# A change to a kernel

A Trainium2 kernel in Tile for eight cores. Each change is traced through the code before it is run; then its result is given, and at the end why.

## The inputs

From the reference program:

~~~python
D_MODEL = 1024
BATCH = 1
SEQ = 512
DEPTH = 1
HEAD_DIM = 64
MEM_LEN = 256
GRID_W = 64
NA_HEADS = D_MODEL // (2 * HEAD_DIM)
NA_WIN_ROWS = 8
NA_WIN_COLS = 16
DIL_PAIRS = ((128, 1), (512, 4), (2048, 16))
DIL_GROUPS = len(DIL_PAIRS)
DIL_HEADS_PER_GROUP = D_MODEL // (4 * HEAD_DIM)
DIL_HEADS = DIL_GROUPS * DIL_HEADS_PER_GROUP
DIL_BLOCK = 128
MEM_HEADS = 4
T5_BUCKETS = 32
T5_MAX_DIST = 1024
N_GROUPS = 4
EXPERTS_PER_GROUP = 8
N_EXPERTS = N_GROUPS * EXPERTS_PER_GROUP
TOP_K = 2
D_EXPERT = D_MODEL // 2
MOE_BLOCK = 256
EPS = 1e-6
NEG_INF = -1e30
NA_W = NA_HEADS * HEAD_DIM
DIL_W = DIL_HEADS * HEAD_DIM
DIL_OUT_W = DIL_HEADS_PER_GROUP * HEAD_DIM
MEM_W = MEM_HEADS * HEAD_DIM
IN_COLS = 3 * NA_W + 3 * DIL_W + MEM_W
MIX_W = NA_W + DIL_OUT_W + MEM_W
IN_SPLITS = (NA_W, 2 * NA_W, 3 * NA_W, 3 * NA_W + DIL_W, 3 * NA_W + 2 * DIL_W, 3 * NA_W + 3 * DIL_W)
kernel_name = 'hybrid_natten_dilated_memory_hmoe_encoder'
_drawn_inputs = setup_float32
def setup_float32(seed: int = 0) -> dict:
    key = jax.random.key(0)
    ks = jax.random.split(key, 18)
    f32 = jnp.float32
    def nrm(k, shape, sc):
        return jax.random.normal(k, shape, f32) * sc
    L = DEPTH
    return {
        'x': nrm(ks[0], (BATCH, SEQ, D_MODEL), 1.0),
        'mem': nrm(ks[1], (BATCH, MEM_LEN, D_MODEL), 1.0),
        'g_mix': 1.0 + nrm(ks[2], (L, D_MODEL), 0.02),
        'w_in': nrm(ks[3], (L, D_MODEL, IN_COLS), D_MODEL ** -0.5),
        'qk_gain': 1.0 + nrm(ks[4], (L, 3, 2, HEAD_DIM), 0.02),
        'na_rpb': nrm(ks[5], (L, NA_HEADS, 2 * NA_WIN_ROWS - 1, 2 * NA_WIN_COLS - 1), 0.1),
        't5_table': nrm(ks[6], (T5_BUCKETS, DIL_HEADS), 0.1),
        'g_mem': 1.0 + nrm(ks[7], (L, D_MODEL), 0.02),
        'w_mem_kv': nrm(ks[8], (L, D_MODEL, 2 * MEM_W), D_MODEL ** -0.5),
        'w_out': nrm(ks[9], (L, MIX_W, D_MODEL), MIX_W ** -0.5),
        'g_ffn': 1.0 + nrm(ks[10], (L, D_MODEL), 0.02),
        'w_r1': nrm(ks[11], (L, D_MODEL, N_GROUPS), D_MODEL ** -0.5),
        'b_r1': nrm(ks[12], (L, N_GROUPS), 0.01),
        'w_r2': nrm(ks[13], (L, D_MODEL, N_EXPERTS), D_MODEL ** -0.5),
        'b_r2': nrm(ks[14], (L, N_EXPERTS), 0.01),
        'w1': nrm(ks[15], (L, N_EXPERTS, D_MODEL, D_EXPERT), D_MODEL ** -0.5),
        'w3': nrm(ks[16], (L, N_EXPERTS, D_MODEL, D_EXPERT), D_MODEL ** -0.5),
        'w2': nrm(ks[17], (L, N_EXPERTS, D_EXPERT, D_MODEL), D_EXPERT ** -0.5),
    }
def setup_float32(seed=0):
    import zlib
    import numpy as np
    out = dict(_drawn_inputs(seed))
    spreads = {}
    factors = {'g_mix': 3.76,
     'qk_gain': 4.464,
     'na_rpb': 2.933,
     't5_table': 3.163,
     'g_mem': 8.0,
     'b_r1': 23.648,
     'b_r2': 31.448,
     'g_ffn': 8.0}
    for name, (base, spread) in spreads.items():
        noise = np.random.default_rng([zlib.crc32(name.encode()), seed]).standard_normal(out[name].shape)
        drawn = base * np.exp(spread * noise) if base else spread * noise
        out[name] = jnp.asarray(drawn.astype(out[name].dtype))
    for name, factor in factors.items():
        out[name] = (out[name] * factor).astype(out[name].dtype)
    return out
def setup_inputs():
    return {k: jnp.asarray(v).astype(jnp.bfloat16) for k, v in setup_float32(0).items()}
~~~

## The kernel

This version passes the check below. Parts that the changes do not touch are left out, as marked.

~~~python
import math
import ml_dtypes
import numpy as np
from concourse import bass, mybir
F32 = mybir.dt.float32
BF = mybir.dt.bfloat16
F16 = mybir.dt.float16
I32 = mybir.dt.int32
SYNC = mybir.DependencyInfo(mybir.DependencyClass.Sync, mybir.DependencyReason.DATA)
AF = mybir.ActivationFunctionType
OP = mybir.AluOpType
AX = mybir.AxisListType
AP = bass.AP
EPS = 1e-6
NEG = -1e30
GROUPS = [list(range(8))]
ALL = ("core_a", "core_b", "hbm")
def input_shard_spec():
    return {
        "w1": (None, ALL, None, None),
        "w3": (None, ALL, None, None),
        "w2": (None, ALL, None, None),
    }
def t5_bucket(rel):
    rel = np.asarray(rel)
    n = np.abs(rel)
    upper = (rel > 0).astype(np.int64) * 16
    nf = np.maximum(n, 1).astype(np.float32)
    large = 8 + (np.log(nf / np.float32(8)) / np.float32(math.log(1024 / 8)) * np.float32(8)).astype(np.int64)
    return upper + np.where(n < 8, n, np.minimum(large, 15))
def bias_onehots():
    oh = np.zeros((2, 33, 8, 256), np.float32)
    n = np.arange(-127, 128)
    for s in range(2):
        deltas = [-1, 0, 1] + ([1, 2, 3] if s == 0 else [-3, -2, -1])
        vecs = [(4 * n + dl, 64, 1) for dl in deltas] + [(4 * n, 256, 4), (4 * n, 1024, 16)]
        for v, (d, half, dil) in enumerate(vecs):
            ok = (np.abs(d) <= half) & (d % dil == 0)
            b = t5_bucket(d)
            idx = np.where(ok, b, 32)
            oh[s, idx, v, np.arange(255)] = 1.0
    return oh.reshape(2, 33, 2048)
def na_masks():
    i = np.arange(128)
    cc = 15 - i % 16
    m = np.zeros((128, 3, 2, 4, 8, 4), np.float32)
    j = np.arange(16)
    def window(c, kc):
        c0 = np.clip(c - 8, 0, 48)
        return np.where((kc[None, :] >= c0[:, None]) & (kc[None, :] < c0[:, None] + 16), 0.0, NEG)
    edge = np.where(j < 8, 56 + j, j - 8)
    for v, (c, ka, kb) in enumerate(((cc, edge, 8 + j), (16 + cc, 8 + j, 24 + j), (48 + cc, 40 + j, edge))):
        m[:, v, 0] = window(c, ka).reshape(128, 4, 1, 4)
        m[:, v, 1] = window(c, kb).reshape(128, 4, 1, 4)
    return m.reshape(128, 768)
def consts():
    eye = np.eye(128, dtype=np.float32)
    tri = (np.arange(128)[:, None] <= np.arange(128)[None, :]).astype(np.float32)
    i = np.arange(128)
    permd, permn = np.zeros((128, 128), np.float32), np.zeros((128, 128), np.float32)
    permd[127 - ((i % 8) * 16 + (i // 8 - 2) % 16), i] = 1.0
    permn[(7 - i // 4 % 8) * 16 + 15 - (4 * (i // 32) + i % 4), i] = 1.0
    iota = np.broadcast_to(np.arange(1, 65, dtype=np.float32), (128, 64))
    return np.concatenate([eye, permd, permn, tri, np.ones((128, 128), np.float32), iota, na_masks()], axis=1)
def kernel(tc, ins, outs):
    nc = tc.nc
    V, S, T, G, Y = nc.vector, nc.scalar, nc.tensor, nc.gpsimd, nc.sync
    bf16 = ml_dtypes.bfloat16
    c16_d = nc.inline_tensor(consts().astype(bf16), name="c16")
    sel = np.zeros((128, 4, 64), np.float32)
    for a in range(4):
        sel[np.arange(128), a, 16 * a + np.arange(128) % 16] = 1.0
    sel_d = nc.inline_tensor(sel.reshape(128, 256).astype(bf16), name="sel16")
    eye_d = nc.inline_tensor(np.eye(128, dtype=np.float32), name="eye32")
    oh_d = nc.inline_tensor(bias_onehots().astype(bf16), name="t5oh")
    ms_d = nc.dram_tensor("ms_scratch", [512], F32)
    tv_d = nc.dram_tensor("t5_scratch", [8 * 256], BF)
    rp_d = nc.dram_tensor("rpb_scratch", [512], BF)
    pid = Y.partition_id()
    s_y, j_y = pid % 2, pid // 2
    pid_g = G.partition_id()
    s_g, j_g = pid_g % 2, pid_g // 2
    pid_a = S.partition_id()
    s_a = pid_a % 2
    pid_t = T.partition_id()
    s_t = pid_t % 2
    x_in, mem_in, w_in, wm_in = ins["x"][0], ins["mem"][0], ins["w_in"][0], ins["w_mem_kv"][0]
    import contextlib
    with contextlib.ExitStack() as es:
        P1 = es.enter_context(tc.sbuf_pool(name="persist", bufs=1))
        PS = es.enter_context(tc.psum_pool(name="psS", bufs=3))
        PT = es.enter_context(tc.psum_pool(name="psT", bufs=2))
        def ps_s(shape, dt=F32, name="sbank"):
            return PS.tile(shape, dt, name=name, tag="S")
        def ps_t(shape, dt=F32, name="tbank"):
            return PT.tile(shape, dt, name=name, tag="T")
        E1s = contextlib.ExitStack()
        E1 = E1s.enter_context(tc.sbuf_pool(name="early", bufs=1))
        W = E1s.enter_context(tc.sbuf_pool(name="work", bufs=2))
        R1s = contextlib.ExitStack()
        R1 = R1s.enter_context(tc.sbuf_pool(name="proj", bufs=1, side="right"))
        w1s = P1.tile([128, 4, 8, 512], BF, name="w1s")
        w3s = P1.tile([128, 4, 8, 512], BF, name="w3s")
        wo = P1.tile([128, 3, 4, 1024], BF, name="wo")
        with tc.manual_schedule(engines={mybir.EngineType.PE, mybir.EngineType.Activation, mybir.EngineType.DVE, mybir.EngineType.Pool, mybir.EngineType.SP}):
            wz = P1.tile([128, 512], BF, name="wz")
            V.memset(wz[:], 0.0)
            tiny = P1.tile([128, 1], F32, name="tiny")
            def warm(n, after=None):
                wp = ps_t([64, 512])
                for i in range(n):
                    m = T.matmul(wp[:], lhsT=wz[:, 0:64], rhs=wz[:], start=True, stop=True)
                    if i == 0 and after is not None:
                        tc.add_manual_dep(m.ins, after.ins.name, SYNC, reason="keeps the clock up")
            S.activation(out=tiny[:], in_=wz[:, 0:1], func=AF.Exp)
            warm(9)
            c16 = P1.tile([128, 1472], BF, name="c16")
            x = R1.tile([128, 4, 1024], BF, name="x")
            wd = R1.tile([128, 8, 10, 64], BF, name="wd")
            wn = R1.tile([128, 8, 3, 64], BF, name="wn")
            mm = R1.tile([128, 2, 1024], BF, name="mm")
            wm = R1.tile([128, 8, 2, 64], BF, name="wm")
            eye = P1.tile([128, 128], F32, name="eye")
            gx = P1.tile([128, 8], BF, name="gx")
            gm = P1.tile([128, 8], BF, name="gm")
            gf = P1.tile([128, 8], BF, name="gf")
            gains = P1.tile([128, 6], BF, name="gains")
            S.dma_start(out=c16[:, 0:128], in_=c16_d[:, 0:128])
            S.dma_start(out=gx[:], in_=ins["g_mix"][0].rearrange("(p k) -> p k", k=8))
            S.dma_start(out=gm[:], in_=ins["g_mem"][0].rearrange("(p k) -> p k", k=8))
            for c2 in range(2):
                for p0, nx, off in ((16, 14, 0), (0, 2, 56)):
                    Y.dma_start(
                        out=x[p0:p0 + 8 * nx, 2 * c2:2 * c2 + 2, :],
                        in_=AP(x_in.tensor, x_in.offset + (off + 2 * c2) * 1024, [[4096, nx], [65536, 8], [1024, 2], [1, 1024]]),
                    )
            w_pk = w_in.rearrange("(p k) c -> p k c", k=8)
            gsrc = ins["qk_gain"][0].rearrange("a b d -> d (a b)")
            for n, k in enumerate((0, 4, 1, 5, 2, 6, 3, 7)):
                Y.dma_start(out=wd[:, k], in_=AP(w_pk.tensor, w_pk.offset + 1536 + 64 * j_y + 4096 * k, [[8 * 4096, 128], [256, 10], [1, 64]]))
# ... lines 141 to 148 left out
            for h in range(2):
                Y.dma_start(out=gains[64 * h:64 * h + 64, :], in_=gsrc)
            Y.dma_start(out=gf[:], in_=ins["g_ffn"][0].rearrange("(p k) -> p k", k=8))
            idb, permd, permn, tri, ones, iota = (c16[:, o:o + n] for o, n in ((0, 128), (128, 128), (256, 128), (384, 128), (512, 128), (640, 64)))
            namask = c16[:, 704:1472].rearrange("p (v h x r c) -> p v h x r c", v=3, h=2, x=4, r=8)
            wr = P1.tile([128, 8, 36], BF, name="wr")
            Y.dma_start(out=wr[:, :, 0:4], in_=ins["w_r1"][0].rearrange("(p k) n -> p k n", k=8))
            Y.dma_start(out=wr[:, :, 4:36], in_=ins["w_r2"][0].rearrange("(p k) n -> p k n", k=8))
            rb = P1.tile([64, 36], BF, name="rb")
            Y.dma_start(out=rb[:, 0:4], in_=ins["b_r1"][0:1, :].to_broadcast([64, 4]))
            Y.dma_start(out=rb[:, 4:36], in_=ins["b_r2"][0:1, :].to_broadcast([64, 32]))
            xr = P1.tile([64, 1024], BF, name="xr")
            for c in range(4):
                Y.dma_start(out=xr[16 * c:16 + 16 * c, :], in_=AP(x_in.tensor, x_in.offset + pid * 65536 + 1024 * c, [[4096, 16], [1, 1024]]))
            sel = P1.tile([128, 4, 64], BF, name="sel")
            Y.dma_start(out=sel[:], in_=sel_d.rearrange("p (a t) -> p a t", a=4))
            wo_in = ins["w_out"][0]
            chain = []
            def bulk(out, in_):
                d = Y.dma_start(out=out, in_=in_)
                if len(chain) >= 3:
                    tc.add_manual_dep(d.ins, chain[-3].ins.name, SYNC, reason="few in flight")
                chain.append(d)
            for k2 in range(2):
                bulk(wo[:, 0, 2 * k2:2 * k2 + 2], wo_in[0:512].rearrange("(q k) c -> q k c", k=4)[:, 2 * k2:2 * k2 + 2])
            for kind in range(2):
                for j in range(4):
                    bulk(wo[32 * j:32 * j + 32, 1 + kind].rearrange("p k c -> p (k c)"), AP(wo_in.tensor, wo_in.offset + 1024 * (512 + 256 * kind + 64 * j), [[0, 2], [4096, 16], [1, 4096]]))
            for e in range(4):
                for w_s, nm in ((w1s, "w1"), (w3s, "w3")):
                    for k2 in range(4):
                        if 8 * e + 4 * (nm == "w3") + k2 < 26:
                            bulk(w_s[:, e, 2 * k2:2 * k2 + 2], ins[nm][0][e].rearrange("(p k) f -> p k f", k=8)[:, 2 * k2:2 * k2 + 2])
            snd = P1.tile([64, 8, 3, 64], F16, name="snd")
            t5c = E1.tile([33, 3], BF, name="t5c")
            V.memset(t5c[:], NEG)
            rpz = E1.tile([1, 512], BF, name="rpz")
            V.memset(rpz[:], 0.0)
            toh = R1.tile([33, 2048], BF, name="toh")
            t5s = ins["t5_table"]
            G.dma_start(out=rpz[0:1, 8:473], in_=ins["na_rpb"][0][bass.ds(pid_g, 1)].rearrange("o r c -> o (r c)"))
            G.dma_start(out=toh[:], in_=oh_d[bass.ds(s_g, 1)].rearrange("o p c -> p (o c)"))
            G.dma_start(out=t5c[0:32, :], in_=AP(t5s.tensor if hasattr(t5s, "tensor") else t5s, j_g + 0, [[12, 32], [4, 3]]))
            gx32 = P1.tile([128, 8], F32, name="gx32")
            gm32 = P1.tile([128, 8], F32, name="gm32")
            gf32 = P1.tile([128, 8], F32, name="gf32")
            idh = P1.tile([128, 128], F16, name="idh")
# ... lines 196 to 200 left out
            ms = E1.tile([128, 4], F32, name="ms")
            msa = E1.tile([128, 10], F32, name="msa")
            def square_sum(eng, src, dst):
                junk = W.tile([128, 1024], BF, name="junk")
                if eng is S:
                    S.activation(out=junk[:], in_=src, func=AF.Square, accum_out=dst)
                else:
                    V.scalar_tensor_tensor(out=junk[:], in0=src, scalar=1.0, in1=src, op0=OP.mult, op1=OP.mult, accum_out=dst)
            square_sum(S, x[:, 0, :], ms[:, 0:1])
            square_sum(V, x[:, 1, :], ms[:, 1:2])
            xh = R1.tile([128, 8, 512], BF, name="xh")
            xl = R1.tile([128, 8, 512], BF, name="xl")
            xk = x[:].rearrange("a r (p k) -> a r k p", k=8)
            xts = [ps_s([128, 4, 512], BF) for _ in range(2)]
            for r2 in range(2):
                for k2 in range(2):
                    for r in (2 * r2, 2 * r2 + 1):
                        for k in range(4):
                            T.transpose(xts[k2][:, k, 128 * r:128 * r + 128], xk[:, r, 4 * k2 + k, :], idb)
            for kk in (0, 4, 1, 5, 2, 6, 3, 7):
                xhv, xlv = (z[:, kk, :].rearrange("p (n c) -> p c n", c=4) for z in (xh, xl))
                xtv = xts[kk // 4][:, kk % 4, :].rearrange("p (c n) -> p c n", c=4)
                S.activation(out=xhv, in_=xtv, func=AF.Copy, scale=gx32[:, kk:kk + 1])
                V.scalar_tensor_tensor(out=xlv, in0=xtv, scalar=gx32[:, kk:kk + 1], in1=xhv, op0=OP.mult, op1=OP.subtract)
            t5p = ps_t([128, 16])
            for v in range(8):
                for h in range(2):
                    T.matmul(t5p[:, 2 * v + h:2 * v + h + 1], lhsT=toh[:, 256 * v + 128 * h:256 * v + 128 * h + 128], rhs=t5c[:, max(v - 5, 0):max(v - 5, 0) + 1], start=True, stop=True, skip_group_check=True)
            t5v = E1.tile([128, 16], BF, name="t5v")
            V.tensor_copy(out=t5v[:], in_=t5p[:])
            G.dma_start(out=tv_d[:].rearrange("(v p) -> p v", p=128), in_=t5v[:])
            nraw = E1.tile([128, 256], BF, name="nraw")
            rpt = rp_d[:]
            G.dma_start(out=nraw[:, 0:249], in_=AP(rpt.tensor, rpt.offset, [[31, 8], [1, 16], [1, 249]]))
            draw = E1.tile([128, 8, 128], BF, name="draw")
# ... lines 236 to 241 left out
            mhalf = P1.tile([128, 4], F32, name="mhalf")
            G.memset(mhalf[:], -0.5)
            ex = E1.tile([128, 10], F32, name="ex")
            rx = E1.tile([128, 10], F32, name="rx")
            exb = E1.tile([128, 26], F32, name="exb")
            def token_scales(a, n):
                sl = slice(a, a + n)
                G.tensor_scalar(out=ex[:, sl], in0=msa[:, sl], scalar1=1.0 / 1024, scalar2=EPS, op0=OP.mult, op1=OP.add)
                G.tensor_tensor(out=rx[:, sl], in0=ex[:, sl], in1=mhalf[:, 0:n], op=OP.pow)
                G.tensor_scalar(out=ex[:, sl], in0=ex[:, sl], scalar1=EPS, scalar2=None, op0=OP.mult)
            token_scales(0, 4)
            G.tensor_copy(out=exb[:, 0:14].rearrange("p (u t) -> p u t", u=2), in_=ex[:, 0:2].unsqueeze(2).to_broadcast([128, 2, 7]))
# ... lines 254 to 256 left out
            def cls_lhs(xx, k, b):
                a = xx[:, k, :]
                return AP(a.tensor, a.offset + offs[b], [list(a.ap[0]), [4, 128]], dep_tracking_offset=a.offset)
            for r in range(2):
                square_sum(S, mm[:, r, :], msa[:, 8 + r:9 + r])
            mh = R1.tile([128, 8, 256], BF, name="mh")
            ml = R1.tile([128, 8, 256], BF, name="ml")
            mk = mm[:].rearrange("a r (p k) -> a r k p", k=8)
            ua = ps_s([128, 2, 512])
            ub = ps_t([128, 4, 128])
            for n, k in enumerate((0, 4, 1, 5, 2, 6, 3, 7)):
# ... lines 268 to 275 left out
                if n == 5:
                    mts = [ps_s([128, 4, 256], BF) for _ in range(2)]
                    for kk in range(8):
                        for r in range(2):
                            T.transpose(mts[kk // 4][:, kk % 4, 128 * r:128 * r + 128], mk[:, r, kk, :], idb)
                    for kk in (0, 4, 1, 5, 2, 6, 3, 7):
                        mtk = mts[kk // 4][:, kk % 4, :]
                        S.activation(out=mh[:, kk, :], in_=mtk, func=AF.Copy, scale=gm32[:, kk:kk + 1])
                        V.scalar_tensor_tensor(out=ml[:, kk, :], in0=mtk, scalar=gm32[:, kk:kk + 1], in1=mh[:, kk, :], op0=OP.mult, op1=OP.subtract)
            sq = E1.tile([128, 18, 64], F32, name="sq")
            sq7 = sq[:, 0:14, :].rearrange("p (u t) c -> p u t c", u=2)
# ... lines 287 to 300 left out
            R1s.close()
            R2 = es.enter_context(tc.sbuf_pool(name="late", bufs=1, side="right", reuse_waits="tile"))
            w2s = R2.tile([128, 4, 4, 1024], BF, name="w2s")
            rcv = R2.tile([128, 4, 192], F16, name="rcv")
            zt = R2.tile([128, 4, 1024], BF, name="zt")
            gt = R2.tile([128, 4, 4], F32, name="gt")
            pieces = ((0, 512), (512, 768), (768, 1024))
            rc2 = [R2.tile([128, 4, c1 - c0], BF, name=f"rc2{n}") for n, (c0, c1) in enumerate(pieces)]
            fin = [R2.tile([128, 4, c1 - c0], BF, name=f"fin{n}") for n, (c0, c1) in enumerate(pieces)]
            token_scales(8, 2)
            G.tensor_copy(out=exb[:, 16:18], in_=ex[:, 8:10])
            gprod = P1.tile([128, 3], F32, name="gprod")
            gv = gains[:].rearrange("p (a b) -> p a b", b=2)
            G.tensor_tensor(out=gprod[:], in0=gv[:, :, 0], in1=gv[:, :, 1], op=OP.mult)
            G.tensor_scalar(out=gprod[:], in0=gprod[:], scalar1=0.125, scalar2=None, op0=OP.mult)
            gq2 = P1.tile([128, 1], F32, name="gq2")
            G.tensor_copy(out=gq2[0:64], in_=gprod[0:64, 2:3])
            G.tensor_copy(out=gq2[64:128], in_=gprod[64:128, 1:2])
            G.dma_start(out=msa[:, 4:8], in_=ms_d[:].rearrange("(t p) -> p t", t=4))
            dbias = E1.tile([128, 8, 128], BF, name="dbias")
# ... lines 321 to 326 left out
            nbias = E1.tile([128, 3, 2, 128], BF, name="nbias")
# ... lines 328 to 333 left out
            wr32 = P1.tile([128, 8, 36], F32, name="wr32")
            G.tensor_tensor(out=wr32[:], in0=wr[:], in1=gf[:].unsqueeze(2).to_broadcast([128, 8, 36]), op=OP.mult)
            G.tensor_copy(out=gf32[:], in_=gf[:])
            cc = es.enter_context(tc.collective(replica_groups=GROUPS, shared_outs=[t[:] for t in (rcv, zt, gt, *rc2, *fin)], sems=9))
            def rsqrt(out, in_, shape):
                n = shape[1]
                y = out
                t = W.tile([128, 18], F32, name="newt")[0:shape[0], 0:n]
                V.tensor_scalar(out=y.bitcast(I32), in0=in_.bitcast(I32), scalar1=1, scalar2=None, op0=OP.logical_shift_right)
                V.tensor_scalar(out=y.bitcast(I32), in0=y.bitcast(I32), scalar1=-1, scalar2=0x5F3759DF, op0=OP.mult, op1=OP.add)
                for _ in range(2):
                    V.tensor_tensor(out=t, in0=y, in1=y, op=OP.mult)
                    V.scalar_tensor_tensor(out=t, in0=t, scalar=-0.5, in1=in_, op0=OP.mult, op1=OP.mult)
                    V.scalar_tensor_tensor(out=y, in0=t, scalar=1.5, in1=y, op0=OP.add, op1=OP.mult)
            st = E1.tile([128, 18], F32, name="st")
            rs = E1.tile([128, 18], F32, name="rs")
# ... lines 350 to 353 left out
            qn = E1.tile([128, 2, 8, 64], F32, name="qn")
# ... lines 355 to 359 left out
            kn = E1.tile([128, 2, 64], F32, name="kn")
# ... lines 361 to 363 left out
            vd = E1.tile([128, 2, 3, 64], F16, name="vd")
            vo = E1.tile([128, 2, 64], F16, name="vo")
            vm = E1.tile([128, 2, 64], F16, name="vm")
# ... lines 367 to 372 left out
            qT = E1.tile([128, 2, 2, 128], F32, name="qT")
            k01 = E1.tile([128, 4, 128], F32, name="k01")
            k2m = E1.tile([128, 2, 128], F32, name="k2m")
# ... lines 376 to 382 left out
            sqn = W.tile([128, 1024], BF, name="junk")[:].bitcast(F32).rearrange("p (s c) -> p s c", c=64)
# ... lines 384 to 391 left out
            stn = E1.tile([128, 8], F32, name="stn")
            rn = E1.tile([128, 8], F32, name="rn")
# ... lines 394 to 396 left out
            nq = E1.tile([128, 4, 2, 64], F32, name="nq")
            vn = E1.tile([128, 4, 64], F16, name="vn")
# ... lines 399 to 402 left out
            den = E1.tile([128, 8], F32, name="den")
            mxs = E1.tile([128, 8], F32, name="mxs")
            rden = E1.tile([128, 8], F32, name="rden")
            pd = E1.tile([128, 2, 768], F16, name="pd")
            pm = E1.tile([128, 2, 256], F16, name="pm")
            pn = E1.tile([128, 4, 256], F16, name="pn")
# ... lines 409 to 423 left out
            qnT = E1.tile([64, 5, 128], F32, name="qnT")
            knT = E1.tile([64, 5, 128], F32, name="knT")
# ... lines 426 to 439 left out
            pdT = E1.tile([128, 2, 6, 128], F16, name="pdT")
# ... lines 441 to 462 left out
            pmT = E1.tile([128, 4, 128], F16, name="pmT")
# ... lines 464 to 471 left out
            pnT = E1.tile([128, 8, 128], F16, name="pnT")
# ... lines 473 to 475 left out
            osb = E1.tile([128, 4, 64], F16, name="osb")
# ... lines 477 to 491 left out
            onb = E1.tile([128, 4, 64], F16, name="onb")
            V.tensor_tensor(out=onb[:], in0=ovs[:, 4:8], in1=rden[:, 4:8].unsqueeze(2).to_broadcast([128, 4, 64]), op=OP.mult)
            ntp = ps_s([64, 4, 128], F16)
            for t in range(4):
                T.transpose(ntp[:, t, :], onb[:, t, :], idh[:])
            ndst = snd[:, :, 0, :].rearrange("p r (c x) -> p r c x", c=4)
            nsrc = ntp[:].rearrange("p t (x r c) -> p r c (t x)", r=8, x=4)
            last_snd = V.tensor_copy(out=ndst, in_=nsrc)
            warm(7, after=last_snd)
        E1s.close()
        L = es.enter_context(tc.sbuf_pool(name="late2", bufs=1, reuse_waits="tile"))
        W = es.enter_context(tc.sbuf_pool(name="work2", bufs=2, reuse_waits="tile"))
        inc = cc.remote_dma_broadcast_einops(rcv[:], snd[:].rearrange("p s k f -> p s (k f)"), remote_sem=cc.sems[0], rearrange="R (p k) S f -> S (R p) k f", sizes={"k": 4})
        cc.wait_inc(cc.sems[0], inc, acquire=[rcv[:]])
        xps = [ps_s([128, 512]) for _ in range(2)]
        xph = [xps[0][0:64], xps[1][64:128]]
        for h in range(2):
            T.matmul(xph[h], lhsT=idb[0:64, 0:64], rhs=xr[:, 512 * h:512 * h + 512], start=True, stop=False, skip_group_check=True)
        for i in range(12):
            kind, k = divmod(i, 4)
            for h in range(2):
                T.matmul(xph[h], lhsT=rcv[:, k, 64 * kind:64 * kind + 64], rhs=wo[:, kind, k, 512 * h:512 * h + 512], start=False, stop=(i == 11), skip_group_check=True)
        x2 = L.tile([64, 1024], F32, name="x2")
        ss = L.tile([64, 3], F32, name="ss")
        r2 = L.tile([64, 1], F32, name="r2")
        jk = [L.tile([64, 512], BF, name=f"jk{h}") for h in range(2)]
        z = L.tile([64, 1024], BF, name="z")
        S.activation(out=jk[0][:], in_=xph[0], func=AF.Square, scale=1.0 / 32, accum_out=ss[:, 0:1])
        V.tensor_copy(out=x2[:, 512:1024], in_=xph[1])
        S.activation(out=jk[1][:], in_=xph[1], func=AF.Square, scale=1.0 / 32, accum_out=ss[:, 1:2])
        V.tensor_copy(out=x2[:, 0:512], in_=xph[0])
        G.tensor_scalar(out=ss[:, 2:3], in0=ss[:, 0:1], scalar1=ss[:, 1:2], scalar2=EPS, op0=OP.add, op1=OP.add)
        G.tensor_tensor(out=r2[:], in0=ss[:, 2:3], in1=mhalf[0:64, 0:1], op=OP.pow)
        S.activation(out=z[:, 0:512], in_=xph[0], func=AF.Copy, scale=r2[:])
        V.tensor_scalar(out=z[:, 512:1024], in0=xph[1], scalar1=r2[:], scalar2=None, op0=OP.mult)
        inc = cc.remote_dma_broadcast_einops(zt[:], z[:], remote_sem=cc.sems[1], repeat="R (a p) f -> S (R p) a f", sizes={"a": 4})
        cc.wait_inc(cc.sems[1], inc, acquire=[zt[:]])
        x2v = x2[:].rearrange("t (p k) -> t k p", k=8)
        x2T = [L.tile([128, 4, 64], F32, name=f"x2T{q}") for q in range(2)]
        xtp = [ps_t([128, 4, 64]) for _ in range(2)]
        for k in range(8):
            T.transpose(xtp[k // 4][:, k % 4, :], x2v[:, k, :], eye[0:64, 0:64])
        S.copy(out=x2T[0][:], in_=xtp[0][:])
        V.tensor_copy(out=x2T[1][:], in_=xtp[1][:])
        lg = ps_t([64, 36])
        for k in range(8):
            T.matmul(lg[:], lhsT=x2T[k // 4][:, k % 4, :], rhs=wr32[:, k, :], start=(k == 0), stop=(k == 7))
        Lg = L.tile([64, 36], F32, name="Lg")
        lgop = V.scalar_tensor_tensor(out=Lg[:], in0=lg[:], scalar=r2[:], in1=rb[:], op0=OP.mult, op1=OP.add)
        warm(6, after=lgop)
        sm = L.tile([64, 4], F32, name="sm")
        e1 = L.tile([64, 4], F32, name="e1")
        V.tensor_reduce(out=sm[:, 0:1], in_=Lg[:, 0:4], axis=AX.X, op=OP.max, negate=True)
        S.activation(out=e1[:], in_=Lg[:, 0:4], func=AF.Exp, bias=sm[:, 0:1], accum_out=sm[:, 1:2])
        pen = L.tile([64, 4], F32, name="pen")
        V.tensor_scalar(out=pen[:], in0=Lg[:, 0:4], scalar1=sm[:, 0:1], scalar2=0.0, op0=OP.add, op1=OP.is_lt)
        Lm = L.tile([64, 4, 8], F32, name="Lm")
        V.scalar_tensor_tensor(out=Lm[:], in0=pen[:].unsqueeze(2).to_broadcast([64, 4, 8]), scalar=NEG, in1=Lg[:, 4:36].rearrange("t (g e) -> t g e", g=4), op0=OP.mult, op1=OP.add)
        Lf = Lm[:].rearrange("t g e -> t (g e)")
        t8 = L.tile([64, 8], F32, name="t8")
        V.max(out=t8[:], in_=Lf)
        dl = L.tile([64, 32], F32, name="dl")
        V.tensor_scalar(out=dl[:], in0=Lf, scalar1=t8[:, 0:1], scalar2=None, op0=OP.subtract)
        msk = L.tile([64, 32], F32, name="msk")
        V.tensor_scalar(out=msk[:], in0=Lf, scalar1=t8[:, 1:2], scalar2=None, op0=OP.is_ge)
        e2 = L.tile([64, 32], F32, name="e2")
        S.activation(out=e2[:], in_=dl[:], func=AF.Exp)
        S.activation(out=tiny[0:64], in_=e2[:, 0:1], func=AF.Silu)
        e2m = L.tile([64, 32], F32, name="e2m")
        V.scalar_tensor_tensor(out=e2m[:], in0=e2[:], scalar=1.0, in1=msk[:], op0=OP.mult, op1=OP.mult, accum_out=sm[:, 2:3])
        V.tensor_scalar(out=sm[:, 3:4], in0=sm[:, 2:3], scalar1=sm[:, 1:2], scalar2=None, op0=OP.mult)
        V.reciprocal(out=sm[:, 3:4], in_=sm[:, 3:4])
        gate = L.tile([64, 8, 4], F32, name="gate")
        V.tensor_scalar(out=gate[:].rearrange("t s e -> t (s e)"), in0=e2m[:], scalar1=sm[:, 3:4], scalar2=None, op0=OP.mult)
        inc = cc.remote_dma_broadcast_einops(gt[:], gate[:], remote_sem=cc.sems[2], rearrange="R (a p) S e -> S (R p) a e", sizes={"a": 4})
        cc.wait_inc(cc.sems[2], inc, acquire=[gt[:]])
        mk = L.tile([128, 4, 4], BF, name="mk")
        V.tensor_scalar(out=mk[:], in0=gt[:], scalar1=0.0, scalar2=None, op0=OP.is_gt)
        ghl = L.tile([128, 4, 2, 4], BF, name="ghl")
        cum = ps_t([128, 5, 4])
        for a in range(4):
            for b in range(a):
                T.matmul(cum[:, a, :], lhsT=ones, rhs=mk[:, b, :], start=(b == 0), stop=False, skip_group_check=True)
            T.matmul(cum[:, a, :], lhsT=tri, rhs=mk[:, a, :], start=(a == 0), stop=True, skip_group_check=True)
        for a in range(4):
            T.matmul(cum[:, 4, :], lhsT=ones, rhs=mk[:, a, :], start=(a == 0), stop=(a == 3), skip_group_check=True)
        pos = L.tile([128, 16], BF, name="pos")
        posop = V.tensor_tensor(out=pos[:].rearrange("p (a e) -> p a e", a=4), in0=cum[:, 0:4], in1=mk[:], op=OP.mult)
        warm(4, after=posop)
        pos32 = L.tile([128, 16], F32, name="pos32")
        def onehot(out, p):
            V.tensor_tensor(out=out[:].rearrange("p a (e s) -> p (a e) s", s=64), in0=p[:].unsqueeze(2).to_broadcast([128, 16, 64]), in1=iota.unsqueeze(1).to_broadcast([128, 16, 64]), op=OP.is_equal)
        oneh = L.tile([128, 4, 256], BF, name="oneh")
        onehot(oneh, pos)
        cnt = L.tile([1, 1], I32, name="cnt")
        V.tensor_reduce(out=cnt[:], in_=cum[0:1, 4, :], axis=AX.X, op=OP.max)
        V.tensor_tensor(out=pos32[:].rearrange("p (a e) -> p a e", a=4), in0=cum[:, 0:4], in1=mk[:], op=OP.mult)
        V.tensor_copy(out=ghl[:, :, 0, :], in_=gt[:])
        V.tensor_tensor(out=ghl[:, :, 1, :], in0=gt[:], in1=ghl[:, :, 0, :], op=OP.subtract)
        povs = L.tile([128, 1, 512], F32, name="povs")
        povf = L.tile([128, 4, 1024], BF, name="povf")
        G.memset(povf[:], 0.0)
        part = [L.tile([128, 4, c1 - c0], BF, name=f"part{n}") for n, (c0, c1) in enumerate(pieces)]
        zv = zt[:].rearrange("t a (p k) -> t a k p", k=8)
        def gather(oh, xg):
            for k in range(8):
                gp = (ps_t if k % 2 else ps_s)([128, 256])
                for a in range(4):
                    T.matmul(gp[:], lhsT=zv[:, a, k, :], rhs=oh[:, a, :], start=(a == 0), stop=(a == 3))
                if k % 2 == 0:
                    S.activation(out=xg[:, k, :], in_=gp[:], func=AF.Copy, scale=gf32[:, k:k + 1])
                else:
                    V.tensor_scalar(out=xg[:, k, :], in0=gp[:], scalar1=gf32[:, k:k + 1], scalar2=None, op0=OP.mult)
        def slot_side(oh, sT, gs):
            stp = ps_s([128, 8, 128], BF)
            gsp = ps_t([128, 2, 8])
            for pr in range(2):
                for a in range(4):
                    T.transpose(stp[:, 4 * pr + a, :], oh[:, a, 128 * pr:128 * pr + 128], idb)
            for pr in range(2):
                for a in range(4):
                    T.matmul(gsp[:, pr, :], lhsT=oh[:, a, 128 * pr:128 * pr + 128], rhs=ghl[:, a].rearrange("p h e -> p (h e)"), start=(a == 0), stop=(a == 3), skip_group_check=True)
            S.copy(out=sT[:].rearrange("p r a t -> p (r a t)"), in_=stp[:].rearrange("p r t -> p (r t)"))
            gsb = W.tile([128, 2, 8], F32, name="gsb")
            V.tensor_copy(out=gsb[:], in_=gsp[:])
            for pr in range(2):
                for h in range(2):
                    rows = slice(64 * h, 64 * h + 64)
                    e = 2 * pr + h
                    V.tensor_tensor(out=gs[rows, pr:pr + 1], in0=gsb[rows, pr, e:e + 1], in1=gsb[rows, pr, 4 + e:5 + e], op=OP.add)
        def ffn1(e, xg, act):
            hp = ps_t([128, 2, 4, 64])
            for wi, w in enumerate((w1s, w3s)):
                wv = w[:, e].rearrange("p k (f m) -> p k m f", m=4)
                for m in range(4):
                    for k in range(8):
                        T.matmul(hp[:, wi, m, :], lhsT=wv[:, k, m, :], rhs=xg[:, k, 64 * e:64 * e + 64], start=(k == 0), stop=(k == 7), skip_group_check=True)
            sl = W.tile([128, 4, 64], F32, name="sl")
            S.activation(out=sl[:], in_=hp[:, 0], func=AF.Silu)
            V.tensor_tensor(out=act[:, e], in0=sl[:], in1=hp[:, 1], op=OP.mult)
        def ffn2(n, pr, act, yp):
            c0, c1 = pieces[n]
            for m in range(4):
                for h in range(2):
                    T.matmul(yp[64 * h:64 * h + 64, :], lhsT=act[:, 2 * pr + h, m, :], rhs=w2s[:, 2 * pr + h, m, c0:c1], start=(m == 0), stop=(m == 3), skip_group_check=True)
        def gated(yp, gs, ysb):
            S.activation(out=ysb[:, 0, :], in_=yp[0], func=AF.Copy, scale=gs[:, 0:1])
            V.tensor_scalar(out=ysb[:, 1, :], in0=yp[1], scalar1=gs[:, 1:2], scalar2=None, op0=OP.mult)
        def scatter(n, sT, ysb, add):
            c0, c1 = pieces[n]
            for a in range(4):
                op_ = (ps_s, ps_t)[a % 2]([128, 512])[:, 0:c1 - c0]
                by_pe = not add and a % 2 == 0
                for pr in range(2):
                    T.matmul(op_, lhsT=sT[:, pr, a, :], rhs=ysb[:, pr, :], start=(pr == 0), stop=(pr == 1 and not by_pe))
                more = povf[:, a, c0:c1]
                if by_pe:
                    T.matmul(op_, lhsT=idb, rhs=more, start=False, stop=True)
                    S.copy(out=part[n][:, a], in_=op_)
                else:
                    V.tensor_tensor(out=more if add else part[n][:, a], in0=op_, in1=more, op=OP.add)
        xg = L.tile([128, 8, 256], BF, name="xg")
        sT = L.tile([128, 2, 4, 128], BF, name="sT")
        gs = L.tile([128, 2], F32, name="gs")
        act = L.tile([128, 4, 4, 64], BF, name="act")
        ysb = [L.tile([128, 2, c1 - c0], BF, name=f"ysb{n}") for n, (c0, c1) in enumerate(pieces)]
        cv = nc.values_load(cnt[0:1, 0:1], min_val=0, max_val=512)
        over = (cv + 63) // 64 - 1
        with tc.If(over > 0):
            posw = L.tile([128, 16], F32, name="posw")
            oh_ = L.tile([128, 4, 64], BF, name="oh_o")
            V.tensor_copy(out=posw[:], in_=pos32[:])
            with tc.For_i(0, over):
                V.tensor_scalar(out=posw[:], in0=posw[:], scalar1=64.0, scalar2=None, op0=OP.subtract)
                with tc.For_i(0, 4) as e:
                    one = bass.ds(e, 1)
                    xg_ = xg[:, :, 0:64]
                    V.tensor_tensor(out=oh_[:], in0=posw[:].rearrange("p (a e) -> p a e", a=4)[:, :, one].to_broadcast([128, 4, 64]), in1=iota.unsqueeze(1).to_broadcast([128, 4, 64]), op=OP.is_equal)
                    gp = ps_t([128, 8, 64])
                    for k in range(8):
                        for a in range(4):
                            T.matmul(gp[:, k, :], lhsT=zv[:, a, k, :], rhs=oh_[:, a, :], start=(a == 0), stop=(a == 3), skip_group_check=True)
                    V.tensor_tensor(out=xg_, in0=gp[:], in1=gf32[:].unsqueeze(2).to_broadcast([128, 8, 64]), op=OP.mult)
                    stp = ps_t([64, 4, 128], BF)
                    for a in range(4):
                        T.transpose(stp[:, a, :], oh_[:, a, :], idb)
                    S.copy(out=sT[0:64, 0], in_=stp[:])
                    gsp = ps_t([64, 2])
                    for a in range(4):
                        T.matmul(gsp[:], lhsT=oh_[:, a, :], rhs=ghl[:, a, :, one].rearrange("p h o -> p (h o)"), start=(a == 0), stop=(a == 3))
                    V.tensor_reduce(out=gs[0:64, 0:1], in_=gsp[:], axis=AX.X, op=OP.add)
                    hp = ps_s([64, 2, 512])
                    for wi, w in enumerate((w1s, w3s)):
                        for k in range(8):
                            T.matmul(hp[:, wi, :], lhsT=xg[:, k, 0:64], rhs=w[:, one, k, :].rearrange("p o f -> p (o f)"), start=(k == 0), stop=(k == 7))
                    slo = povs[0:64, 0]
                    S.activation(out=slo, in_=hp[:, 0], func=AF.Silu)
                    V.tensor_tensor(out=ysb[0][0:64, 0, :], in0=slo, in1=hp[:, 1], op=OP.mult)
                    atp = ps_t([128, 4, 64], BF)
                    for m in range(4):
                        T.transpose(atp[:, m, :], ysb[0][0:64, 0, :].rearrange("t (f m) -> t m f", m=4)[:, m, :], idb[0:64, 0:64])
                    V.tensor_copy(out=act[:, 0], in_=atp[:])
                    yp = ps_s([64, 2, 512])
                    for n in range(2):
                        for m in range(4):
                            T.matmul(yp[:, n, :], lhsT=act[:, 0, m, :], rhs=w2s[:, one, m, 512 * n:512 * n + 512].rearrange("p o d -> p (o d)"), start=(m == 0), stop=(m == 3))
                    V.tensor_scalar(out=ysb[0][0:64], in0=yp[:], scalar1=gs[0:64, 0:1], scalar2=None, op0=OP.mult)
                    for a in range(4):
                        op_ = ps_s([128, 2, 512])
                        for n in range(2):
                            T.matmul(op_[:, n, :], lhsT=sT[0:64, 0, a, :], rhs=ysb[0][0:64, n, :], start=True, stop=True)
                        V.tensor_tensor(out=povf[:, a], in0=op_[:].rearrange("p n d -> p (n d)"), in1=povf[:, a], op=OP.add)
        for n in range(2):
            late = [(w_s[:, 3, 2 * k2:2 * k2 + 2], ins[nm][0][3].rearrange("(p k) f -> p k f", k=8)[:, 2 * k2:2 * k2 + 2])
                    for w_s, nm in ((w1s, "w1"), (w3s, "w3")) for k2 in range(4) if 24 + 4 * (nm == "w3") + k2 >= 26] if n == 0 else []
            late += [(w2s[:, e, :, 512 * n:512 * n + 512], ins["w2"][0][e].rearrange("(p m) d -> p m d", m=4)[:, :, 512 * n:512 * n + 512]) for e in range(4)]
            for out, in_ in late:
                bulk(out, in_)
        gather(oneh, xg)
        ffn1(0, xg, act)
        slot_side(oneh, sT, gs)
        for e in range(1, 4):
            ffn1(e, xg, act)
        fo = [L.tile([64, c1 - c0], BF, name=f"fo{n}") for n, (c0, c1) in enumerate(pieces)]
        def y_of(n):
            c0, c1 = pieces[n]
            yp = [(ps_t if n == 1 else ps_s)([128, 512])[:, 0:c1 - c0] for _ in range(2)]
            for pr in range(2):
                ffn2(n, pr, act, yp[pr])
            return yp
        def send(n):
            inc = cc.remote_dma_broadcast_einops(rc2[n][:], part[n][:], remote_sem=cc.sems[3 + n], rearrange="R (S p) a f -> S (R p) a f", sizes={"p": 16})
            cc.wait_inc(cc.sems[3 + n], inc, acquire=[rc2[n][:]])
        def reduce_and_store(n):
            c0, c1 = pieces[n]
            rp = ps_t([64, 512])[:, 0:c1 - c0]
            for a in range(4):
                T.matmul(rp, lhsT=sel[:, a, :], rhs=rc2[n][:, a, :], start=(a == 0), stop=(a == 3))
            V.tensor_tensor(out=fo[n][:], in0=rp, in1=x2[:, c0:c1], op=OP.add)
            inc = cc.remote_dma_broadcast_einops(fin[n][:], fo[n][:], remote_sem=cc.sems[6 + n], repeat="R (a p) f -> S (R p) a f", sizes={"a": 4})
            cc.wait_inc(cc.sems[6 + n], inc, acquire=[fin[n][:]])
            Y.dma_start(out=outs[0][0].rearrange("(q a) d -> q a d", a=4)[:, :, c0:c1], in_=fin[n][:])
        ys = y_of(0)
        gated(ys, gs, ysb[0])
        ys = y_of(1)
        scatter(0, sT, ysb[0], False)
        send(0)
        gated(ys, gs, ysb[1])
        ys = y_of(2)
        scatter(1, sT, ysb[1], False)
        send(1)
        gated(ys, gs, ysb[2])
        scatter(2, sT, ysb[2], False)
        send(2)
        for n in range(3):
            reduce_and_store(n)
~~~

## The check

Each version is built for the chip and then run in the instruction-level simulator with its race detector on. The run must end, and the outputs must be finite and agree with the reference within bounds. A version can fail by a data race, a semaphore race, a deadlock, NaN or inf, wrong values, a read of memory that it has not written, or a refusal by the build. The simulator fills memory that was never written with NaN and refuses most reads of bytes that still belong to an earlier tile. Tile gives a tile its slot at its first write; tiles of one tag take their slots in the order in which the code first writes them, while other ready work may be reordered; a deadlock over slots is found when the kernel is built.

## Change 1, to the kernel above

~~~diff
--- before.py
+++ after.py
@@ -60,7 +60,7 @@
     permd, permn = np.zeros((128, 128), np.float32), np.zeros((128, 128), np.float32)
     permd[127 - ((i % 8) * 16 + (i // 8 - 2) % 16), i] = 1.0
     permn[(7 - i // 4 % 8) * 16 + 15 - (4 * (i // 32) + i % 4), i] = 1.0
-    iota = np.broadcast_to(np.arange(1, 65, dtype=np.float32), (128, 64))
+    iota = np.broadcast_to(np.where(np.arange(1,65)>24,9999,np.arange(1,65)).astype(np.float32), (128, 64))
     return np.concatenate([eye, permd, permn, tri, np.ones((128, 128), np.float32), iota, na_masks()], axis=1)
 def kernel(tc, ins, outs):
     nc = tc.nc
@@ -656,13 +656,13 @@
         act = L.tile([128, 4, 4, 64], BF, name="act")
         ysb = [L.tile([128, 2, c1 - c0], BF, name=f"ysb{n}") for n, (c0, c1) in enumerate(pieces)]
         cv = nc.values_load(cnt[0:1, 0:1], min_val=0, max_val=512)
-        over = (cv + 63) // 64 - 1
+        over = (cv + 23) // 24 - 1
         with tc.If(over > 0):
             posw = L.tile([128, 16], F32, name="posw")
             oh_ = L.tile([128, 4, 64], BF, name="oh_o")
             V.tensor_copy(out=posw[:], in_=pos32[:])
             with tc.For_i(0, over):
-                V.tensor_scalar(out=posw[:], in0=posw[:], scalar1=64.0, scalar2=None, op0=OP.subtract)
+                V.tensor_scalar(out=posw[:], in0=posw[:], scalar1=24.0, scalar2=None, op0=OP.subtract)
                 with tc.For_i(0, 4) as e:
                     one = bass.ds(e, 1)
                     xg_ = xg[:, :, 0:64]
~~~

### Trace

1. Hunk 1 alters the constant `iota` (columns 640:704 of `c16`, bf16): values 1..24, then 9999 forty times, shape still [128, 64]. Hunk 2 alters `over` from `(cv + 63) // 64 - 1` to `(cv + 23) // 24 - 1`, a register value steering `tc.If` and `tc.For_i`. The last edit alters the amount subtracted from `posw` ([128, 16] F32) per trip from 64 to 24. No tile, pool tag, bank or semaphore is added, and no shape changes.

2. Does the new constant survive bf16? 1..24 are exact, and 9999 rounds to 9984. `pos` is at most 512, so no position equals 9984. A masked token has `pos` 0, then -24, -48 and so on, matching nothing. In bf16 `pos`, values above 256 may round, but none lands in 1..24. `oneh` therefore gets valid columns 0..23 per expert and forty zero columns, which is finite data.

3. Do the trips cover each position once? The main path serves 1..24. Trip 0 subtracts 24 and serves 25..48; trip 1 serves 49..72. For a count of 25, `over` is 48 // 24 - 1 = 1; for 24 it is 47 // 24 - 1 = 0; for 72 it is 95 // 24 - 1 = 2. The last trip at count 512 has `over` = 535 // 24 - 1 = 21, reaching 22 * 24 = 528. A count of 0 gives -1, and `over > 0` is false. The arithmetic is consistent.

4. Is the `If` body now entered? `gate` is nonzero for two of 32 experts per token (`t8[:, 1:2]` with `is_ge`), so 512 tokens give about 1024 assignments, a mean of 32 per expert. By pigeonhole some expert holds at least 32. Its core has `cnt` >= 32 and `over` >= 55 // 24 - 1 = 1. With 64 slots, entry needed more than 64 tokens on one expert; with 24, entry on at least one core does not depend on luck.

5. What does the body read, trip 0, e = 0? `posw` is written by `V.tensor_copy` from `pos32`; `oh_`, `xg_`, `sT[0:64, 0]` and `gs[0:64, 0:1]` are each written before use. `slo = povs[0:64, 0]` is written by the Silu before the multiply reads it. `povf` was cleared by `G.memset(povf[:], 0.0)`. `hp` reads `w1s` and `w3s` at e = 0, loaded early because 8*0 + 4 + 3 = 7 < 26.

6. The next reader is `rhs=w2s[:, one, m, 512 * n:512 * n + 512]` into `yp`. Who writes `w2s` before it? The tile is created in `R2` after `R1s.close()`. Its printed loads are `late += [(w2s[:, e, :, 512 * n:512 * n + 512], ...)]`, issued by `bulk(out, in_)` in the `for n in range(2)` loop that stands after the whole `If`. That loop covers all four experts and both column halves, so no printed line fills any part earlier. Could the loads move ahead? They come later in the traced order and overwrite what the body reads, so dependency tracking makes them wait for those reads. Left-out lines between could hold writes, but the complete later load gives no sign of one.

7. What lies in those bytes? `R2` takes the right side, where `x`, `wd`, `xh` and the other `R1` tiles sat. The read meets either bytes belonging to an earlier tile or bytes never written. Either is a read of memory without its own data, met at e = 0 of trip 0.

8. Are the other weights complete? For e = 3 the early condition admits 24 and 25 only: `w1s` chunks k2 = 0, 1. `w1s` chunks 2, 3 and all of `w3s` for e = 3 also come from `late`. At e = 3 `hp` would read unloaded weights too, but e = 0 precedes it.

9. How would the 64-slot version get by? The same instructions exist, but with no count above 64 the branch is skipped and its order relative to the loads never matters.

10. Weighing: slot arithmetic, constants and scratch reuse hold. The finding is that at least one core must enter the overflow body, and its first second-layer matmul reads `w2s` ahead of its load. It is certain on every schedule and precedes any compared output. NaN on the way is the nearest alternative label if the bytes count as merely unfilled; the refusal of the read is the likelier first report.

Verdict before the run: it reads memory that it has not written, or goes out of bounds (chance of passing: 4 in 100).

### Result

The version read memory that it had not written, or went out of bounds.

~~~text
concourse.bass_interp.WorkerFailure: Worker process crashed during simulation: 1 (exit code 1), 2 (exit code 1), 3 (exit code 1), 4 (exit code 1), 5 (exit code 1), 6 (exit code 1), 7 (exit code 1), 8 (exit code 1)
Worker 1 raised RuntimeError: Attempt to read data for sbuf tensor w2s_587 (id: 54) accessed memory that's uninitialized
(The other workers' errors are in this exception's `raised`, and on stderr.)
~~~

## Trying a fix

Steps 6 and 8 already found this fault. The message's uninitialized `w2s_587` is the `w2s` that the `yp` matmul reads; all eight workers failed. A repair has to run the whole `late` loop before `tc.If`, which also mends `w1s` and `w3s` at expert 3 and keeps 24 slots.

~~~diff
--- before.py
+++ after.py
@@ -656,4 +656,10 @@
         act = L.tile([128, 4, 4, 64], BF, name="act")
         ysb = [L.tile([128, 2, c1 - c0], BF, name=f"ysb{n}") for n, (c0, c1) in enumerate(pieces)]
+        for n in range(2):
+            late = [(w_s[:, 3, 2 * k2:2 * k2 + 2], ins[nm][0][3].rearrange("(p k) f -> p k f", k=8)[:, 2 * k2:2 * k2 + 2])
+                    for w_s, nm in ((w1s, "w1"), (w3s, "w3")) for k2 in range(4) if 24 + 4 * (nm == "w3") + k2 >= 26] if n == 0 else []
+            late += [(w2s[:, e, :, 512 * n:512 * n + 512], ins["w2"][0][e].rearrange("(p m) d -> p m d", m=4)[:, :, 512 * n:512 * n + 512]) for e in range(4)]
+            for out, in_ in late:
+                bulk(out, in_)
         cv = nc.values_load(cnt[0:1, 0:1], min_val=0, max_val=512)
         over = (cv + 23) // 24 - 1
@@ -702,10 +708,4 @@
                             T.matmul(op_[:, n, :], lhsT=sT[0:64, 0, a, :], rhs=ysb[0][0:64, n, :], start=True, stop=True)
                         V.tensor_tensor(out=povf[:, a], in0=op_[:].rearrange("p n d -> p (n d)"), in1=povf[:, a], op=OP.add)
-        for n in range(2):
-            late = [(w_s[:, 3, 2 * k2:2 * k2 + 2], ins[nm][0][3].rearrange("(p k) f -> p k f", k=8)[:, 2 * k2:2 * k2 + 2])
-                    for w_s, nm in ((w1s, "w1"), (w3s, "w3")) for k2 in range(4) if 24 + 4 * (nm == "w3") + k2 >= 26] if n == 0 else []
-            late += [(w2s[:, e, :, 512 * n:512 * n + 512], ins["w2"][0][e].rearrange("(p m) d -> p m d", m=4)[:, :, 512 * n:512 * n + 512]) for e in range(4)]
-            for out, in_ in late:
-                bulk(out, in_)
         gather(oneh, xg)
         ffn1(0, xg, act)
~~~

The same 14 loads now precede the branch in program order, so every weight read in the body waits for its data. No tile, byte or semaphore is added. The new risk is the rest of the overflow body, which has not yet run to its end: dynamic slices, nested loops with loads in flight, and the bf16 sums in `povf`. The layouts of `act`, `w2s` and `sT` agree when recounted, so a pass is likely. Chance of passing: 84 in 100.

The patched version passed the check.

The run confirms the cause: the overflow body now runs to its end with outputs in bounds; the patched version was not run on a chip. The patch cures the fault, since the 14 loads now precede the reads in program order. It gives up no part of the change: 24 slots, `over` and the subtraction of 24.0 stand. The moves of the `w2s` loads and of the expert 3 loads were not tested apart.

## Why change 1 failed

A load traced after a read, with no loop around both that would bring the read round again, cannot feed it: the dependency between them only makes the load wait. The rule comes from the code's order, and the two runs bear it out. Before the change the branch guarded by `over > 0` with 64 slots was evidently not taken on this input, so the order of body and loads did not matter.

A chip would be harmed: by the code's order the matmul multiplies by whatever bytes lie in that SBUF region, the overflow tokens' contribution to `povf` would be garbage, and no printed line would report it.

The trace in hindsight. The forecast was right. Step 6 decided it, resting on step 4's pigeonhole count. Step 6's doubt, "Left-out lines between could hold writes", is settled for the bytes read: the failing run found them without an earlier write. Step 7 left open stale bytes of an `R1` tile or unwritten ones; the message reports the latter, "uninitialized". Step 8's second set of late loads recounts correctly (24 + 2 = 26 is not below 26; 24 + 4 = 28), and the patched version loads those chunks before the branch too; no run showed that fault by itself. Step 9's skipped branch is an inference about the input that the earlier pass supports.

To carry over. When a constant that guards a rarely taken branch changes, check that every buffer the branch reads is written by a line traced before that read, either ahead of the branch or inside it, since a load placed after the branch cannot feed it.
